# A change to a kernel

A Trainium2 kernel in raw Bass. Each change is traced through the code before it is run; then its result is given, and at the end why.

## The inputs

From the reference program:

~~~python
D_MODEL = 1024
BATCH = 1
SEQ = 512
DEPTH = 2
N_MIXERS = 4
DN_ALPHA = (2.0 * DEPTH) ** 0.25
DN_BETA = (8.0 * DEPTH) ** -0.25
LN_EPS = 1e-5
GDN_HEADS = 8
GDN_DK = D_MODEL // GDN_HEADS
GDN_DV = D_MODEL // GDN_HEADS
GDN_CONV = 4
GDN_CHUNK = 64
RET_HEADS = 4
RET_DK = D_MODEL // RET_HEADS
RET_DV = 2 * D_MODEL // RET_HEADS
RET_CHUNK = 128
RET_ROPE_BASE = 10000.0
GMLP_CHUNK = 128
GMLP_WIDTH = 2 * D_MODEL
GMLP_GROUPS = 8
SB_HEADS = 16
SB_DH = D_MODEL // SB_HEADS
SB_BLOCK = 128
FFN_HIDDEN = ((8 * D_MODEL // 3 + 255) // 256) * 256
FFN_CONV = 3
F32 = jnp.float32
DEPTH_2 = 1
HG_HEADS = 4
HG_HD = 128
HG_WIDTH = HG_HEADS * HG_HD
HG_CHUNK = 64
NSA_HEADS = 8
NSA_KV_HEADS = 2
NSA_HD = 64
NSA_GROUP = NSA_HEADS // NSA_KV_HEADS
NSA_WIDTH = NSA_HEADS * NSA_HD
NSA_KV_WIDTH = NSA_KV_HEADS * NSA_HD
N_BRANCH = 3
CMP_BLOCK = 32
CMP_STRIDE = 16
CMP_HIDDEN = 256
SLC_BLOCK = 64
SLC_TOPK = 16
SLC_Q_CHUNK = 64
WIN = 512
WIN_Q_BLOCK = 128
ROPE_DIM = NSA_HD // 4
def setup_inputs(seed=0):
    out = dict(first_inputs(seed))
    for name, value in second_inputs(seed + 1).items():
        if name != "x":
            out[name + "_2"] = value
    return out
def setup_inputs(seed=0):
    import zlib
    import numpy as np
    out = dict(_drawn_inputs(seed))
    spreads = {}
    factors = {'cond_b': 8.0,
     'ada_b': 4.429,
     'ffn_conv_b': 8.0,
     'gdn_norm_w': 8.0,
     'norm1_g_2': 6.833,
     'hg_norm_g_2': 22.073,
     'q_norm_g_2': 93.804,
     'k_norm_g_2': 30.593,
     'pe_cmp_2': 200.0,
     'norm2_g_2': 20.198,
     'conv_b_2': 20.775}
    for name, (base, spread) in spreads.items():
        noise = np.random.default_rng([zlib.crc32(name.encode()), seed]).standard_normal(out[name].shape)
        drawn = base * np.exp(spread * noise) if base else spread * noise
        out[name] = __import__('jax').numpy.asarray(drawn.astype(out[name].dtype))
    for name, factor in factors.items():
        out[name] = (out[name] * factor).astype(out[name].dtype)
    return out
~~~

## The kernel

This version passes the check below. Parts that the changes do not touch are left out, as marked.

~~~python
from contextlib import ExitStack
import numpy as np
import concourse.bass as bass
from concourse import mybir
ACT = mybir.ActivationFunctionType
ALU = mybir.AluOpType
F32 = mybir.dt.float32
I32 = mybir.dt.int32
AX = mybir.AxisListType.X
P = 128
D = 1024
T = 512
KC = D // P
# ... lines 14 to 34 left out
        self.n, self.plan, self.engine = 0, plan, engine
    def tick(self, *name):
        self.n += 1
        if name:
            self.plan[(self.engine, *name)] = self.n
        return 1
# ... lines 41 to 73 left out
def program(nc, dr, out, plan):
    loads = load_order()
    load_at = {key: n for n, key in enumerate(loads)}
    with ExitStack() as ctx:
# ... lines 78 to 81 left out
        B = [ctx.enter_context(nc.psum_tensor(f"bank{i}", [P, 512], F32)) for i in range(8)]
        B4 = [b[:, :].rearrange("p (i c) -> p i c", c=P) for b in B]
        pe_done, act_done, dve_done, pool_done = (sem(n) for n in ("pe_done", "act_done", "dve_done", "pool_done"))
# ... lines 85 to 97 left out
        PE, AC, DV, PO = (Steps(plan, e) for e in ("pe", "act", "dve", "pool"))
        DONE = {"pe": pe_done, "act": act_done, "dve": dve_done, "pool": pool_done}
        def at(*name):
            return plan.get(name, 1)
# ... lines 102 to 105 left out
        ident = sb("ident", [P, P])
# ... lines 107 to 111 left out
        mod = sb("mod", [P, 3, 48])
        mod1 = sb("mod1", [P, 3, 48])
        ada_b = sb("ada_b", [P, 3, 48])
# ... lines 115 to 136 left out
        def begin(eng, me, stage):
            n = stages.index(stage) if stage in stages else (stages.append(stage) or len(stages) - 1)
            if n and eng is not None:
# ... lines 140 to 143 left out
        def landed(n):
            return 16 * sum(1 for m in range(n % SLOTS, n + 1, SLOTS) if loads[m] != HOLE)
        def before_in_slot(n):
            return n - SLOTS if loads[n - SLOTS] != HOLE else n - 2 * SLOTS
        def slot_of(pe, key):
            n = load_at[key]
            pe.wait_ge(ring_full[n % SLOTS], landed(n))
            return ring[:, n % SLOTS, :]
        def units(pe, key, kc=KC, width=P):
            v = slot_of(pe, key)
            n = min(SLOT // (kc * width), 4)
            return v[:, 0:n * kc * width].rearrange("p (u k n) -> p u k n", u=n, k=kc)
        def used(key):
            PE.mark("used", load_at[key])
        ada_acc = [region(20480 + n * T, 4, P) for n in range(2)]
        late_acc = ada_acc + [sel[:, 0:4, :], sel[:, 4:8, :], wab[:, :, :].rearrange("p (u k) n -> p u (k n)", u=4)]
        LATE = len(late_acc)
# ... lines 161 to 169 stand in the diff
                acc = acc_of(i, 4 * b + g).rearrange("p u c -> p (u c)")
                last = nc.tensor.matmul(ada_bank(b)[32 * g:32 * g + 32, :], ones[:, 0, 0:32], acc, start=True, stop=True)
            last.then_inc(pe_done, PE.tick("ada_sums", i, b))
        def act_ada_rows(act, i, b):
            act.wait_ge(pe_done, at("pe", "ada_sums", i, b))
            nc.scalar.activation(ada_rows(b), ada_bank(b)[:, :], ACT.Copy).then_inc(act_done, AC.tick("ada_rows", i, b))
# ... lines 176 to 188 stand in the diff
        def pe_ada(pe, i, l):
            pe.wait_ge(dve_done, at("dve", "ada", i, l))
            for u in range(4):
                c = 64 + 48 * i + 4 * l + u
                last = nc.tensor.matmul(B[7][:, c:c + 1], ada_acc[l % 2][:, u, :], ones[:, 0, 0:1], start=True, stop=True)
            last.then_inc(pe_done, PE.tick("ada", i, l))
        first_ada = [region(SLOT * n, SLOT) for n in range(3)]
        FIRST = (0, 2, 1, 3)
        FIRST_BANK = (0, 1, 2, 4)
        first_rows = [region(13312 + n * T, T) for n in range(6)]
        c32, e32 = (region(16384 + n * KC * 32, KC, 32) for n in range(2))
        before, bias1 = small[:, 56:64], small[:, 48:56]
        def pe_first_rows(bank, w, vec32):
            for r in range(2):
                for g in range(4):
                    k = 4 * r + g
                    last = nc.tensor.matmul(B4[bank][32 * g:32 * g + 32, :, :], vec32[:, k, :], w[:, :, k, :], start=(r == 0), stop=(r == 1))
            return last
        def pe_first_columns(bank, row):
            for u in range(4):
                last = nc.tensor.transpose(B4[bank][:, u, :], row[:, u * P:(u + 1) * P], ident[:, :])
# ... lines 210 to 239 left out
        def act_first(act):
# ... lines 241 to 252 left out
            act.wait_ge(dve_done, at("dve", "first", "mod", 3))
            for n in (1, 3, 5, 7):
                act.wait_ge(x_in[n // 2], 16)
                nc.scalar.activation(HT[:, n, :], XT[:, n, :], ACT.Identity, scale=mod1[:, 0, 8 + n:9 + n], bias=mod[:, 0, n:n + 1])\
                    .then_inc(act_done, AC.tick("gdn", "input", n))
            AC.mark("end", "cond")
        def dve_first(dve):
# ... lines 260 to 262 left out
            nc.vector.tensor_scalar(bias1, ada_b[:, 0, 8:16], 1.0, None, ALU.add).then_inc(dve_done, DV.tick())
# ... lines 264 to 268 left out
            def modulated(n):
                nc.vector.tensor_scalar(HT[:, n, :], XT[:, n, :], mod1[:, 0, 8 + n:9 + n], mod[:, 0, n:n + 1], ALU.mult, ALU.add)\
                    .then_inc(dve_done, DV.tick("gdn", "input", n))
            total = small[:, 42:46]
            for m, l in enumerate(FIRST):
                c = 4 * l
                dve.wait_ge(pe_done, at("pe", "first", "columns", m))
                if m:
                    dve.wait_ge(dve_done, at("dve", "first", "mod", m - 1))
# ... lines 278 to 281 left out
                else:
                    nc.vector.tensor_tensor(mod[:, 0, c:c + 4], total, ada_b[:, 0, c:c + 4], ALU.add).then_inc(dve_done, DV.tick())
                DV.mark("first", "mod", m)
            dve.wait_ge(dve_done, at("dve", "first", "mod", 3))
# ... lines 286 to 289 left out
        def dve_ada(dve, i, l, k0=0, k1=KC):
# ... lines 291 to 304 left out
            acc = acc_of(i, l)
# ... lines 306 to 351 left out
        def dve_ahead(dve, tag, i, n, bank):
            g = mod1 if i < 2 else mod
# ... lines 354 to 357 left out
        def pe_gdn_out(pe):
# ... lines 359 to 378 left out
            pe_keep_clock(pe, 13)
        def pe_mix_out(pe):
# ... lines 381 to 388 left out
            pe_keep_clock(pe, 9)
        def pe_sums(pe, tag, last_chunk, has_mean, has_squares=True):
            if has_mean:
# ... lines 392 to 396 left out
            if has_mean:
# ... lines 398 to 401 left out
                nc.tensor.matmul(B[3][:, :], ones[:, 1, :], squares[(KC - 1) % 2], start=False, stop=True)\
                    .then_inc(pe_done, PE.tick(tag, "sums", KC - 1))
            PE.mark("end", tag)
        def act_residual(act, tag, order):
            begin(act, "act", tag)
            for m, n in enumerate(order):
                act.wait_ge(dve_done, at("dve", tag, "res", n))
                if m >= 2:
                    act.wait_ge(dve_done, at("dve", tag, "sq_sum", max(m - 2, 1)))
                nc.scalar.activation(squares[m % 2], XT[:, n, :], ACT.Square).then_inc(act_done, AC.tick(tag, "square", m))
            AC.mark("end", tag)
        def pe_keep_clock(pe, n):
            for _ in range(n):
                nc.tensor.matmul(B[6][:, 0:P], ident[:, :], ident[:, :], start=True, stop=True)
        def pe_squares(pe, tag):
            for n in range(KC):
# ... lines 418 to 423 stand in the diff
        def wait_input(pe, norm, k):
            pe.wait_ge(act_done, at("act", norm, "modulated" if norm == "norm4" else "left", k))
        def up_bank(j):
            return B[2 + j] if j in (2, 3) else B[j % 2]
        def up_kept(j):
            if j in (2, 3):
                return wab[:, 4 * (j - 2):4 * (j - 2) + 4, :].rearrange("p k c -> p (k c)")
            return up_m1[j % 2]
        def pe_up(pe, i):
            tag, norm = f"up{i}", ("norm0", "norm2", "norm5")[i]
            begin(None, None, tag)
            def product(j, name, out_, w, x, first, inputs=None):
                for k in range(4):
                    if inputs is not None:
                        wait_input(pe, norm, inputs + k)
                    last = nc.tensor.matmul(out_, w[:, k, :], x[:, k, :], start=(first and k == 0), stop=(k == 3), skip_group_check=not first)
# ... lines 440 to 444 left out
            def m1(j):
# ... lines 446 to 448 left out
                product(j, "M1", Bg[:, 0:TH], A11, HT[:, 0:4, 0:TH], True, 0 if j == 0 else None)
# ... lines 450 to 481 left out
            for j in range(FC):
# ... lines 483 to 490 left out
                if i < 2:
                    for b in range(2):
                        if j == 8 * b + 8:
                            pe_ada_sums(pe, i + 1, b)
                        if j == 8 * b + 9:
                            pe_ada_columns(pe, i + 1, b)
            PE.mark("end", tag)
        def pe_down(pe, i, has_mean, has_squares=True):
# ... lines 499 to 507 left out
            for p in range(KC // 2):
# ... lines 509 to 515 left out
                product(p, "M1", Bg[:, 0:TH], wa[:, 0:KH2, :], lambda k: hidden[:, k, 0:TH], True)
# ... lines 517 to 525 left out
                        ((0, (tag, "T3", 0)), (6, (tag, "T3", 1))) if p == 0 else ())
                if p:
                    m2()
                used(("down", i, 2 * p))
                if p:
                    pe.wait_ge(act_done, at("act", tag, "m7", p))
                    m4()
                pe.wait_ge(dve_done, at("dve", tag, "S1", p))
                pe.wait_ge(dve_done, at("dve", tag, "c11", p))
                product(p, "M5", Bg[:, TH:T], dn_S1, lambda k: dn_T1[:, k, :], True)
                pe.wait_ge(dve_done, at("dve", tag, "S2", p))
                if p:
                    pe.wait_ge(dve_done, at("dve", tag, "U2", p - 1))
                product(p, "M6", B[6][:, 0:TH], dn_S2, lambda k: dn_T2[:, k, :], True, ((0, (tag, "T2")),) if p == 0 else ())
                if p == 0:
                    pe.wait_ge(act_done, at("act", tag, "m7", p))
                    m4()
# ... lines 543 to 555 stand in the diff
            def square(m):
                act.wait_ge(dve_done, at("dve", tag, "res", ORDER[m]))
                if m >= 2:
                    act.wait_ge(dve_done, at("dve", tag, "sq_sum", max(m - 2, 1)))
                nc.scalar.activation(squares[m % 2], XT[:, ORDER[m], :], ACT.Square).then_inc(act_done, AC.tick(tag, "square", m))
            for p in range(KC // 2):
                if p and has_squares:
                    square(2 * p - 2)
                    square(2 * p - 1)
                act.wait_ge(pe_done, at("pe", tag, "M1", p))
                if p == 0:
                    act.wait_ge(dve_done, at("dve", f"up{i}", "U2", FC - 2))
                else:
                    act.wait_ge(dve_done, at("dve", tag, "U2", p - 1))
# ... lines 570 to 577 stand in the diff
            AC.mark("end", tag)
        def down_weights(dve, i, p):
            tag = f"down{i}"
            wa, wb = (ring[:, load_at[("down", i, 2 * p + n)] % SLOTS, 0:FC * P].rearrange("p (k n) -> p k n", n=P) for n in range(2))
            A11, A12, A21, A22 = wa[:, 0:KH2, :], wa[:, KH2:FC, :], wb[:, 0:KH2, :], wb[:, KH2:FC, :]
            def sum_1():
                for n in range(2):
                    x = load_at[("down", i, 2 * p + n)]
                    dve.wait_ge(ring_full[x % SLOTS], landed(x))
                if p == 0:
                    dve.wait_ge(pe_done, at("pe", f"up{i}", "M4", FC - 1))
                nc.vector.tensor_tensor(dn_S1, A21, A22, ALU.add).then_inc(dve_done, DV.tick(tag, "S1", p))
            def sum_3():
                nc.vector.tensor_tensor(A21, A11, A21, ALU.subtract).then_inc(dve_done, DV.tick(tag, "S3", p))
            def first():
                sum_1()
                sum_3()
# ... lines 595 to 607 left out
        def dve_down(dve, i, gate, mi, has_mean, has_squares=True):
            tag = f"down{i}"
            g = mod1 if mi < 2 else mod
            n_sum = [0]
            def add(n, half, src, gated, name=None):
                cols = (slice(0, TH), slice(TH, T), slice(0, T))[half]
                x = XT[:, n, cols]
                if half == 2:
                    x = x.rearrange("p (a t) -> p a t", a=2)
                ins = nc.vector.scalar_tensor_tensor(out=x, in0=src, scalar=g[:, mi, gate + n:gate + n + 1], in1=x, op0=ALU.mult, op1=ALU.add)
                ins.then_inc(dve_done, DV.tick(tag, *name) if name else DV.tick())
            def taken(n):
                m = n_sum[0]
                n_sum[0] += 1
                if has_mean and 0 < m < KC - 1:
                    dve.wait_ge(dve_done, DV.n)
                    nc.vector.tensor_tensor(x_sum, XT[:, ORDER[0], :] if m == 1 else x_sum, XT[:, n, :], ALU.add)\
                        .then_inc(dve_done, DV.tick(tag, "x_sum", m))
            for p in range(KC // 2):
                Bg, Bx, a, b = B[p % 2], B[4 + p % 2], 2 * p, 2 * p + 1
# ... lines 628 to 635 stand in the diff
                dve.wait_ge(pe_done, at("pe", tag, "M2", p))
                if p == 0 and i < 2:
                    dve.wait_ge(pool_done, at("pool", ("norm0", "norm2")[i], "affine"))
                add(a, 0, Bg[:, 0:TH], g, ("c11", p))
                if p == 0:
                    down_weights(dve, i, 0)[1]()
                    dve_tokens(dve, i, 2)
                dve.wait_ge(pe_done, at("pe", tag, "M5", p))
                dve.wait_ge(act_done, at("act", tag, "m7", p))
                nc.vector.tensor_tensor(up_t, Bg[:, TH:T], up_m7, ALU.add).then_inc(dve_done, DV.tick(tag, "t", p))
                dve.wait_ge(dve_done, at("dve", tag, "t", p))
                add(b, 1, up_t, g)
                if p == 0:
                    down_weights(dve, i, 0)[2]()
                if i < 2 and p < 2:
                    dve_ada(dve, i + 1, 10 + p)
                if p + 1 < KC // 2:
# ... lines 653 to 684 left out
        def dve_residual(dve, tag, gate, i, has_mean, order, bank):
            begin(dve, "dve", tag)
            g = mod1 if i < 2 else mod
            ups = {"gdn_out": 0, "mix_out": 2}
            for m, n in enumerate(order):
# ... lines 690 to 693 left out
                if has_mean and 0 < m < KC - 1:
# ... lines 695 to 708 left out
        def dve_combine(dve, which, i, sc, sh, scaled):
            g, b = lnp[:, which, :, 0], lnp[:, which, :, 1]
            if sc is not None:
                dve_modulation(dve, g, b, i, sc, sh)
            if scaled is not None:
                nc.vector.tensor_scalar(comb_v[:, 2, :], g, ALPHA if scaled else 1.0, None, ALU.mult).then_inc(dve_done, DV.tick())
                nc.vector.tensor_scalar(comb_v[:, 3, :], b, ALPHA if scaled else 1.0, None, ALU.mult).then_inc(dve_done, DV.tick())
        def dve_modulation(dve, g, b, i, sc, sh):
# ... lines 717 to 720 left out
            nc.vector.tensor_tensor(comb_v[:, 1, :], comb_v[:, 1, :], mod[:, i, sh:sh + KC], ALU.add).then_inc(dve_done, DV.tick())
        def dve_layer_norm(dve, tag, stats, which, i, sc, sh, scaled):
# ... lines 723 to 742 left out
            for m, part in enumerate(parts):
# ... lines 744 to 748 left out
                nc.vector.tensor_tensor(x, x, wide(rstd, part), ALU.mult).then_inc(dve_done, DV.tick(tag, "normed", c, n0))
                if n1 == n0 + 2:
                    DV.mark(tag, "normed", c, n0 + 1)
# ... lines 752 to 754 left out
        def dve_whole_norm(dve, tag):
# ... lines 756 to 759 left out
            for n in range(KC):
                nc.vector.tensor_tensor(XT[:, n, :], XT[:, n, :], B[2][:, :], ALU.subtract).then_inc(dve_done, DV.tick())
                if n == 3:
                    dve.wait_ge(act_done, at("act", tag, "rstd"))
                    dve.wait_ge(dve_done, DV.n)
                    for m in range(4):
                        nc.vector.tensor_tensor(XT[:, m, :], XT[:, m, :], rstd, ALU.mult).then_inc(dve_done, DV.tick(tag, "normed", m))
                if n > 3:
                    dve.wait_ge(dve_done, DV.n)
                    nc.vector.tensor_tensor(XT[:, n, :], XT[:, n, :], rstd, ALU.mult).then_inc(dve_done, DV.tick(tag, "normed", n))
# ... lines 770 to 776 left out
        def act_layer_norm(act, tag, stats, hooks):
# ... lines 778 to 785 left out
            for c, cols in enumerate(HALVES):
                for n in range(KC):
                    act.wait_ge(dve_done, at("dve", tag, "normed", c, n))
                    nc.scalar.activation(HT[:, n, cols], XT[:, n, cols], ACT.Identity, bias=comb_v[:, 1, n:n + 1], scale=comb_v[:, 0, n:n + 1])\
                        .then_inc(act_done, AC.tick(tag, READY[c], n))
                    if (c, n) in hooks:
                        hooks[(c, n)]()
            AC.mark("end", tag)
        def act_square_norm(act, tag, stats):
            begin(None, None, tag)
            act_root_tables()
            act.wait_ge(pe_done, at("pe", stats, "sums", KC - 1))
            nc.scalar.activation(mean2, B[2][:, :], ACT.Square).then_inc(act_done, AC.tick(tag, "mean2"))
            act.wait_ge(dve_done, at("dve", tag, "var"))
            act_rsqrt(act, rstd, rstd, 4).then_inc(act_done, AC.tick(tag, "rstd"))
            for n in range(KC):
                act.wait_ge(dve_done, at("dve", tag, "normed", n))
                if n >= 2:
# ... lines 804 to 809 stand in the diff
            for n in range(KC):
                pool.wait_ge(act_done, at("act", tag, after, n))
                nc.gpsimd.tensor_scalar(XT[:, n, :], XT[:, n, :], comb_v[:, 2, n:n + 1], comb_v[:, 3, n:n + 1], ALU.mult, ALU.add)\
                    .then_inc(pool_done, PO.tick(tag, "affine", n))
            PO.mark(tag, "affine")
            PO.mark("end", tag)
        def act_rms(act, tag, stats, hooks=None):
            begin(None, None, tag)
            if hooks is None:
                act.wait_ge(pe_done, at("pe", stats, "sums", KC - 1))
                act_rsqrt(act, rstd, B[3][:, :], 5).then_inc(act_done, AC.tick(tag, "rstd"))
                for n in range(KC):
                    act.wait_ge(dve_done, at("dve", tag, "normed", n))
                    nc.scalar.activation(HT[:, n, :], HT[:, n, :], ACT.Identity, bias=comb_v[:, 1, n:n + 1])\
                        .then_inc(act_done, AC.tick(tag, "modulated", n))
            else:
                act_root_tables()
                act.wait_ge(pe_done, at("pe", stats, "sums", KC - 1))
                for c, cols in enumerate(HALVES):
                    act_rsqrt(act, rstd[:, cols], B[3][:, cols], 5).then_inc(act_done, AC.tick(tag, "rstd", c))
                for c, cols in enumerate(HALVES):
                    for n in range(KC):
                        act.wait_ge(dve_done, at("dve", tag, "normed", c, n))
                        nc.scalar.activation(HT[:, n, cols], HT[:, n, cols], ACT.Identity, bias=comb_v[:, 1, n:n + 1])\
                            .then_inc(act_done, AC.tick(tag, READY[c], n))
                        if (c, n) in hooks:
                            hooks[(c, n)]()
            AC.mark("end", tag)
# ... lines 838 to 843 stand in the diff
                for n in range(KC):
                    dve.wait_ge(pool_done, at("pool", affine, "affine", n))
                    nc.vector.scalar_tensor_tensor(out=HT[:, n, :], in0=XT[:, n, :], scalar=comb_v[:, 0, n:n + 1], in1=rstd,
                                                   op0=ALU.mult, op1=ALU.mult).then_inc(dve_done, DV.tick(tag, "normed", n))
            else:
                dve.wait_ge(dve_done, DV.n)
                for c, cols in enumerate(HALVES):
                    dve.wait_ge(act_done, at("act", tag, "rstd", c))
                    for n in range(KC):
                        nc.vector.scalar_tensor_tensor(out=HT[:, n, cols], in0=XT[:, n, cols], scalar=comb_v[:, 0, n:n + 1], in1=rstd[:, cols],
                                                       op0=ALU.mult, op1=ALU.mult).then_inc(dve_done, DV.tick(tag, "normed", c, n))
            DV.mark("end", tag)
        def conv(dve, out_, src, taps, width):
            nc.vector.tensor_scalar(out_, src[:, :], taps(width - 1), None, ALU.mult).then_inc(dve_done, DV.tick())
            for j in range(1, width):
                dve.wait_ge(dve_done, DV.n)
                last = nc.vector.scalar_tensor_tensor(out=out_[:, j:], in0=src[:, 0:T - j], scalar=taps(width - 1 - j), in1=out_[:, j:],
# ... lines 861 to 898 left out
        def dve_up(dve, i):
# ... lines 900 to 942 left out
            for j in range(FC + 1):
# ... lines 944 to 956 left out
                if i < 2 and j in (10, 18):
                    dve_ada_columns(dve, i + 1, (j - 10) // 8)
# ... lines 959 to 979 left out
        def act_keep_m1(act, i, j):
            tag = f"up{i}"
            act.wait_ge(pe_done, at("pe", tag, "M1", j))
# ... lines 983 to 988 left out
        def act_up(act, i):
# ... lines 990 to 1007 left out
            for j in range(FC + 1):
# ... lines 1009 to 1014 left out
                if i < 2 and j in (9, 17):
                    act_ada_rows(act, i + 1, (j - 9) // 8)
# ... lines 1017 to 1020 left out
        def dve_mod(dve, i, c0, c1, l):
            dve.wait_ge(pe_done, at("pe", "ada", i, l))
            nc.vector.tensor_tensor(mod[:, i, c0:c1], B[7][:, 64 + 48 * i + c0:64 + 48 * i + c1], ada_b[:, i, c0:c1], ALU.add)\
                .then_inc(dve_done, DV.tick())
            dve.wait_ge(dve_done, DV.n)
            nc.vector.tensor_scalar(mod1[:, i, c0:c1], mod[:, i, c0:c1], 1.0, None, ALU.add).then_inc(dve_done, DV.tick("mod", i, c1))
# ... lines 1027 to 1052 left out
        GDN_ORDER = ("M1", "M7", "M2", "M4", "M5", "M6", "M3")
# ... lines 1054 to 1061 left out
        def pe_steps(pe, h, s0, s1):
            for s in range(s0, s1):
# ... lines 1064 to 1066 left out
                if name == "M1":
# ... lines 1068 to 1115 left out
        def head_row(h):
            return ident[0:GH, h:h + 1].to_broadcast([GH, P])
        def pe_gdn(pe):
# ... lines 1119 to 1130 left out
            for i in range(NT):
                last = nc.tensor.transpose(B4[3][:, i, :], ROWS[:, i * P:(i + 1) * P], ident[:, :])
# ... lines 1133 to 1158 left out
            def lower(h):
                pe.wait_ge(dve_done, at("dve", "gdn", "L", h))
                for i in range(NT):
                    last = nc.tensor.transpose(B4[4][:, i, :], G["L4"][:, i, :], ident[:, :])
                last.then_inc(pe_done, PE.tick("gdn", "LT", h))
            def qk(h):
# ... lines 1165 to 1168 left out
                last.then_inc(pe_done, PE.tick("gdn", "qk", h))
            def ktok(h):
# ... lines 1171 to 1174 left out
                for i in range(NT):
                    last = nc.tensor.transpose(B4[2][:, i, :], G["ks4"][:, i, :], ident[:, :])
                last.then_inc(pe_done, PE.tick("gdn", "ktok", h))
            def vtok(h):
# ... lines 1179 to 1183 left out
                for i in range(NT):
                    last = nc.tensor.transpose(B4[3][:, i, :], G["vs4"][:, i, :], ident[:, :])
# ... lines 1186 to 1198 left out
            qk(0)
            ktok(0)
            for h in range(GH):
# ... lines 1202 to 1217 left out
                for l in range(1, 7):
# ... lines 1219 to 1245 left out
                    if l < 6 and more:
# ... lines 1247 to 1249 left out
                        for i in range(NT):
                            last = nc.tensor.transpose(B4[6][:, i, :], G["E4"][:, i, :], ident[:, :])
# ... lines 1252 to 1275 left out
                for i in range(1, NT):
# ... lines 1277 to 1288 left out
                    if i == NT - 1:
                        last.then_inc(pe_done, PE.tick("gdn", "o", h))
                        if more:
                            qk(h + 1)
# ... lines 1293 to 1297 left out
        def act_gdn(act):
# ... lines 1299 to 1303 left out
            def keep_m1(h, p):
                act.wait_ge(pe_done, at("pe", "gdn", "M1", h, p))
# ... lines 1306 to 1496 left out
        def dve_gdn(dve):
# ... lines 1498 to 1563 left out
            idb = ident[:, :].rearrange("p (a c) -> p a c", a=1).to_broadcast([P, NT, P])
# ... lines 1565 to 1576 left out
            def inner(h):
                dve.wait_ge(pool_done, at("pool", "gdn", "decay", h, 1))
                dve.wait_ge(pe_done, at("pe", "gdn", "qk", h))
# ... lines 1580 to 1583 left out
            def normed(h):
# ... lines 1585 to 1594 left out
            for h in range(GH):
# ... lines 1596 to 1604 left out
                for l in range(1, 7):
# ... lines 1606 to 1613 left out
                    if more:
# ... lines 1615 to 1644 left out
                        elif l == 5 and h:
                            gated(h - 1)
                            normed(h - 1)
# ... lines 1648 to 1654 left out
                    else:
# ... lines 1656 to 1661 left out
                        if l == 1:
                            dve_taps(dve, h, 2, 3, 4)
                            gated(h - 1)
                            normed(h - 1)
# ... lines 1666 to 1703 left out
            normed(GH - 1)
            dve_mod(dve, 0, 44, 48, 11)
            DV.mark("end", "gdn")
        def pool_gdn(pool):
# ... lines 1708 to 1717 left out
            def others(h, p):
# ... lines 1719 to 1723 left out
                pool.wait_ge(pe_done, at("pe", "gdn", "M1", h, p))
# ... lines 1725 to 1781 left out
        def ret_banks(kind, h):
            return 4 - 4 * (h % 2) if kind == "qk" else 4 * (h % 2)
# ... lines 1784 to 1808 left out
        def pe_out(pe, p, name, fresh=True):
            A11, A12, A21, A22 = out_quarters(p)
            Bg, Bx = out_banks[p]
            if name == "M1":
# ... lines 1813 to 1854 left out
        def pe_ret_out(pe):
# ... lines 1856 to 1864 left out
            pe_out(pe, 3, "M1")
# ... lines 1866 to 1869 left out
            pe_keep_clock(pe, 13)
        def act_keep_out(act, name, p):
            act.wait_ge(pe_done, at("pe", "ret_out", name, p))
            if name == "M1":
# ... lines 1874 to 1880 left out
        def act_ret_out(act):
# ... lines 1882 to 1887 left out
            for p in range(4):
# ... lines 1889 to 1892 left out
                if p == 2:
                    act_keep_out(act, "M1", 3)
# ... lines 1895 to 1907 left out
        def out_second(dve, p):
            A11, A12, A21, A22 = out_quarters(p)
            dve.wait_ge(pe_done, at("pe", "ret_out", "M1", p))
# ... lines 1911 to 2006 left out
        def pe_ret(pe):
# ... lines 2008 to 2015 left out
            def product(kind, h, a, name, out_, A, X, cols, first, fresh=True, inputs=None):
                for k in range(4):
                    if inputs is not None:
# ... lines 2019 to 2021 left out
                        left, right = X[:, k, cols + a * P:cols + (a + 1) * P], A[:, k, :]
                    else:
                        left, right = A[:, k, :], X[:, k, cols:cols + TH]
                    last = nc.tensor.matmul(out_, left, right, start=flag, stop=(k == 3), skip_group_check=not (first and fresh))
                last.then_inc(pe_done, PE.tick("ret", name, kind, h, a))
            def first_products(kind, h):
                key = ("ret_" + kind, h)
                if kind == "v":
                    w = slot_of(pe, key).rearrange("p (k n) -> p k n", k=KC)
                    quarters = [w[:, 0:4, 0:TH]] * 2
                else:
                    w = units(pe, key)
                    quarters = [w[:, 2 * a, 0:4, :] for a in range(2)]
                for a in range(2):
                    if kind == "v" and h:
                        if a == 0:
# ... lines 2038 to 2043 stand in the diff
                key = ("ret_" + kind, h)
                if kind == "v":
                    w = slot_of(pe, key).rearrange("p (k n) -> p k n", k=KC)
                    quarters = [(w[:, 0:4, 0:TH], w[:, 4:8, 0:TH], w[:, 0:4, TH:T], w[:, 4:8, TH:T])] * 2
                else:
                    w = units(pe, key)
                    quarters = [(w[:, 2 * a, 0:4, :], w[:, 2 * a, 4:8, :], w[:, 2 * a + 1, 0:4, :], w[:, 2 * a + 1, 4:8, :]) for a in range(2)]
                new = kind == "qk" and h == 0
                if kind != "v" or h:
                    first_products(kind, h)
                if kind == "qk" and h:
                    mean(h - 1)
                for a in range(2):
                    pe.wait_ge(act_done, at("act", "ret", "m1", kind, h, a))
                    product(kind, h, a, "M2", ret_places(kind, h, a)[0], quarters[a][1], HT[:, 4:8, :], 0, False, inputs=4 if new else None)
                if new:
                    first_products("v", 0)
                for a in range(2):
                    if new:
# ... lines 2063 to 2072 stand in the diff
                    pe.wait_ge(act_done, at("act", "ret", "m7", kind, h, a))
                    product(kind, h, a, "M4", ret_places(kind, h, a)[1], quarters[a][3], ret_T[3], 0, False)
                for a in range(2):
                    pe.wait_ge(dve_done, at("dve", "ret", "S1", kind, h, 1 if kind == "v" else a))
                    product(kind, h, a, "M5", ret_places(kind, h, a)[2], quarters[a][0], ret_T[0], 0, True)
                for a in range(2):
                    if kind == "v":
                        pe.wait_ge(dve_done, at("dve", "ret", "t", kind, h, a))
                    pe.wait_ge(dve_done, at("dve", "ret", "S2", kind, h, 1 if kind == "v" else a))
                    product(kind, h, a, "M6", ret_places(kind, h, a)[3], quarters[a][2], ret_T[1], 0, True, fresh=kind != "v")
                for a in range(2):
                    pe.wait_ge(dve_done, at("dve", "ret", "S4", kind, h, 1 if kind == "v" else a))
                    pe.wait_ge(dve_done, at("dve", "ret", "U2" if kind == "v" else "t", kind, h, a))
                    product(kind, h, a, "M3", ret_places(kind, h, a)[2], quarters[a][1], HT[:, 4:8, :], TH, False)
                used(key)
            products("qk", 0)
            for h in range(RH):
# ... lines 2090 to 2106 left out
                if h + 1 < RH:
                    pe.wait_ge(act_done, at("act", "ret", "gate", h, 3))
                    products("qk", h + 1)
            pe_out(pe, 0, "M1")
            mean(RH - 1)
            pe_out(pe, 1, "M1")
            pe_out(pe, 2, "M1")
# ... lines 2114 to 2117 left out
        def dve_ret(dve):
# ... lines 2119 to 2159 left out
            def rope(h, parts=(0, 2)):
                X = 4 - 4 * (h % 2)
                for n in parts:
# ... lines 2163 to 2166 left out
                    dve.wait_ge(dve_done, at("dve", "ret", "c", "qk", h, n // 2))
# ... lines 2168 to 2185 left out
                dve.wait_ge(act_done, at("act", "ret", "std", h))
                for c in range(4):
                    nc.vector.tensor_tensor(OT_r[:, 4 * h + c, :], OT_r[:, 4 * h + c, :], R["rs"], ALU.mult).then_inc(dve_done, DV.tick())
            def gated(h):
                dve.wait_ge(dve_done, DV.n)
                for c in range(4):
                    last = nc.vector.tensor_tensor(OT_r[:, 4 * h + c, :], OT_r[:, 4 * h + c, :], ret_G[:, c, :], ALU.mult)
                last.then_inc(dve_done, DV.tick("ret", "out", h))
            third_sums("qk", 0)
            dve.wait_ge(act_done, at("act", "norm1", "modulated", 7))
            nc.vector.tensor_tensor(ret_T[2], HR[:, 4:8, :], HR[:, 0:4, :], ALU.subtract).then_inc(dve_done, DV.tick("ret", "T3"))
            nc.vector.tensor_tensor(ret_T[0], HR[:, 0:4, :], HL[:, 0:4, :], ALU.subtract).then_inc(dve_done, DV.tick("ret", "T1"))
            dve.wait_ge(dve_done, at("dve", "ret", "T1"))
            nc.vector.tensor_tensor(ret_T[1], HR[:, 4:8, :], ret_T[0], ALU.subtract).then_inc(dve_done, DV.tick("ret", "T2"))
            dve.wait_ge(dve_done, at("dve", "ret", "T2"))
            nc.vector.tensor_tensor(ret_T[3], HL[:, 4:8, :], ret_T[1], ALU.subtract).then_inc(dve_done, DV.tick("ret", "T4"))
            begin(None, None, "ret")
# ... lines 2203 to 2208 stand in the diff
                X = 4 - 4 * (h % 2)
                if h:
                    rope(h)
                    other_sums("v", h)
                    scaled(h - 1)
                else:
                    rope(h, (0,))
                    other_sums("v", h)
                    rope(h, (2,))
                partial("v", h)
                third_sums("g", h)
                quarters("v", h)
                if h:
                    gated(h - 1)
                dve.wait_ge(ret_tables_in, 48 + 16 * h)
                for j in range(NT):
                    dve.wait_ge(pe_done, at("pe", "ret", "score", h, j))
# ... lines 2226 to 2231 left out
                if h + 1 < RH:
                    third_sums("qk", h + 1)
# ... lines 2234 to 2250 left out
                if h + 1 < RH:
                    other_sums("qk", h + 1)
                    third_sums("v", h + 1)
                    partial("qk", h + 1)
                    quarters("qk", h + 1)
# ... lines 2256 to 2268 left out
            DV.mark("end", "ret")
        def pool_ret(pool):
            begin(pool, "pool", "ret")
            for h in range(RH):
                for n, a, b in ((0, "q1", "q2"), (2, "k1", "k2")):
                    pool.wait_ge(dve_done, at("dve", "ret", "rope", h, n))
                    if h and n == 0:
                        pool.wait_ge(pe_done, at("pe", "ret", "score", h - 1, 3))
                    nc.gpsimd.tensor_tensor(R[a], R["ta"], R["tc"], ALU.subtract)
                    nc.gpsimd.tensor_tensor(R[b], R["tb"], R["td"], ALU.add)\
                        .then_inc(pool_done, PO.tick("ret", "ropeq" if n == 0 else "rope", h))
            PO.mark("end", "ret")
        def act_keep_ret(act, name, kind, h, a, before):
            act.wait_ge(pe_done, at("pe", "ret", name, kind, h, a))
            if before is not None:
                act.wait_ge(dve_done, at("dve", "ret", "c", *before, a))
# ... lines 2285 to 2291 stand in the diff
            act.dma_start(ret_sin, dr["ret_sin"]).then_inc(ret_tables_in, 16)
            def keep(name, kind, h, before):
                for a in range(2):
                    act_keep_ret(act, name, kind, h, a, before)
            def squares_of(h):
                for c in range(4):
                    act.wait_ge(dve_done, at("dve", "ret", "centred", h, c))
                    if c >= 2:
                        act.wait_ge(dve_done, at("dve", "ret", "sq_taken", h, 1))
                    nc.scalar.activation(R[f"sq{c % 2}"], OT_r[:, 4 * h + c, :], ACT.Square).then_inc(act_done, AC.tick("ret", "sq", h, c))
            def root(h):
                act_root_tables()
                act.wait_ge(pe_done, at("pe", "ret", "var", h))
                act_rsqrt(act, R["rs"], B[5 - 4 * (h % 2)][:, :], 5).then_inc(act_done, AC.tick("ret", "std", h))
            keep("M7", "qk", 0, None)
            for h in range(RH):
# ... lines 2308 to 2312 left out
                keep("M1", "v", h, ("qk", h))
# ... lines 2314 to 2316 left out
                keep("M7", "v", h, ("qk", h))
                keep("M1", "g", h, ("v", h))
# ... lines 2319 to 2327 left out
                if h + 1 < RH:
                    keep("M1", "qk", h + 1, ("g", h))
                else:
                    act_keep_out(act, "M1", 0)
                squares_of(h)
                if h + 1 < RH:
                    keep("M7", "qk", h + 1, ("g", h))
                else:
                    act_keep_out(act, "M1", 1)
                    act_keep_out(act, "M1", 2)
# ... lines 2338 to 2481 left out
        def pe_hg(pe):
# ... lines 2483 to 2485 left out
            for h in range(HH):
                for t, (kind, x) in enumerate(TASKS):
# ... lines 2488 to 2502 left out
                    elif kind == "kd":
                        pe.wait_ge(dve_done, at("dve", "hg", "q", h, t))
                        for i in range(NT):
                            last = nc.tensor.transpose(B4[3][:, i, :], tiles(HP[t % 3])[:, i, :], ident[:, :])
# ... lines 2507 to 2710 left out
        def pe_nsa(pe):
# ... lines 2712 to 2742 left out
            def rotate(n):
                pe.wait_ge(dve_done, at("dve", "nsa", "normed", n))
# ... lines 2745 to 2753 left out
            for kv in (1, 0):
# ... lines 2755 to 2757 left out
                for hc in range(2):
                    for m in range(2):
                        last = nc.tensor.matmul(B[6][:, (2 * kv + hc) * 2 * NCMP:(2 * kv + hc + 1) * 2 * NCMP],
                                                SIL[CMP_ROWS[0], 2 * kv + m, hc * P:(hc + 1) * P], ident[CMP_ROWS[0], CMP_ROWS[0]],
# ... lines 2762 to 2808 left out
            for n, (r, b, i) in enumerate(ITEMS):
                if n + 2 < len(ITEMS):
                    scores(n + 2)
                for g in range(NG):
# ... lines 2813 to 2818 left out
                    for j in range(NT if b == 0 else i + 1):
                        if b == 0:
                            last = nc.tensor.transpose(B4[2 + g][0:NCMP, j, :], Pn[n % 3][:, 4 * g + j, 0:NCMP], ident[:, :])
                        else:
                            last = nc.tensor.transpose(B4[2 + g][:, j, :], Pn[n % 3][:, 4 * g + j, :], ident[:, :])
# ... lines 2824 to 2828 left out
        def act_nsa(act):
            begin(act, "act", "nsa")
            act_root_tables()
            for n, c in enumerate(NORMED):
# ... lines 2833 to 2836 left out
                if n >= 2:
                    act.wait_ge(dve_done, at("dve", "nsa", "normed", n - 2))
# ... lines 2839 to 2880 left out
        def dve_nsa(dve):
# ... lines 2882 to 2921 left out
            def normed(n):
                c = NORMED[n]
                dve.wait_ge(act_done, at("act", "nsa", "std", n))
                nc.vector.scalar_tensor_tensor(out=NX[:, c, :], in0=NX[:, c, :], scalar=gvec[:, 8 + GAIN[c]:9 + GAIN[c]], in1=rsn[n % 2],
                                               op0=ALU.mult, op1=ALU.mult).then_inc(dve_done, DV.tick("nsa", "normed", n))
# ... lines 2927 to 2933 left out
            for n in range(len(NORMED) - 1):
                normed(n)
# ... lines 2936 to 2940 left out
            normed(len(NORMED) - 1)
# ... lines 2942 to 2994 left out
        def _(pe):
# ... lines 2996 to 3009 left out
            begin(None, None, "norm3"); PE.mark("end", "norm3")
            begin(None, None, "norm4")
            pe_squares(pe, "norm4")
            pe_keep_clock(pe, 11)
# ... lines 3014 to 3020 left out
        def _(sp):
# ... lines 3022 to 3028 left out
            for n in issued:
                key = loads[n]
                if n == 1:
                    table("ident", ident, vectors_in)
                    table("ada_b", ada_b, vectors_in)
# ... lines 3034 to 3065 left out
        def _(act):
# ... lines 3067 to 3080 left out
            act_square_norm(act, "norm3", "down1")
# ... lines 3082 to 3095 left out
        def _(dve):
# ... lines 3097 to 3113 left out
            dve_layer_norm(dve, "norm3", "down1", 3, 2, None, None, False)
            dve_rms(dve, "norm4", 4, 8, 0, "norm3")
# ... lines 3116 to 3122 left out
        def _(pool):
# ... lines 3124 to 3136 left out
            pool_layer_norm(pool, "norm3", "square")
# ... lines 3138 to 3146 left out
def tables():
# ... lines 3148 to 3152 left out
    t = {"ident": np.eye(P, dtype=f), "maskL": low, "maskU": upp}
# ... lines 3154 to 3164 left out
    last = np.arange(NCMP) * CS + CB - 1
# ... lines 3166 to 3189 left out
def layout(x):
# ... lines 3191 to 3194 left out
    for k in ("ident", "maskL", "maskU", "causal", "ones", "comb", "headsum", "rot", "cmask", "ret_cos", "ret_sin", "ret_D"):
        A[k] = t[k]
    A["ada_b"] = np.stack([cols(x["ada_b"][0]), cols(x["ada_b"][1]), cols(x["b_ada_2"][0])], 1)
# ... lines 3198 to 3275 left out
~~~

## The check

Each version is built for the chip and then run in the instruction-level simulator with its race detector on. The run must end, and the outputs must be finite and agree with the reference within bounds. A version can fail by a data race, a semaphore race, a deadlock, NaN or inf, wrong values, a read of memory that it has not written, or a refusal by the build. The simulator fills memory that was never written with NaN and refuses most reads of bytes that still belong to an earlier tile.

## Change 1, to the kernel above

~~~diff
--- before.py
+++ after.py
@@ -161,9 +161,11 @@
         def acc_of(i, l):
             return late_acc[l % LATE] if i else ada_acc[l % 2]
         def ada_rows(b):
-            return acc_of(1, 4 * b + 3).rearrange("p u c -> p (u c)")
+            return acc_of(1, 4 * b + (3 if b < 2 else 1)).rearrange("p u c -> p (u c)")
         def ada_bank(b):
-            return B[6] if b < 2 else B[2]
+            return B[6] if b < 2 else B[1]
+        def ada_turned(b):
+            return B4[7] if b < 2 else B4[2]
         def pe_ada_sums(pe, i, b):
             for g in range(4):
                 pe.wait_ge(dve_done, at("dve", "ada", i, 4 * b + g))
@@ -176,13 +178,13 @@
         def pe_ada_columns(pe, i, b):
             pe.wait_ge(act_done, at("act", "ada_rows", i, b))
             for u in range(4):
-                last = nc.tensor.transpose(B4[7][:, u, :], ada_rows(b)[:, u * P:(u + 1) * P], ident[:, :])
+                last = nc.tensor.transpose(ada_turned(b)[:, u, :], ada_rows(b)[:, u * P:(u + 1) * P], ident[:, :])
             last.then_inc(pe_done, PE.tick("ada_columns", i, b))
         def dve_ada_columns(dve, i, b):
             dve.wait_ge(pe_done, at("pe", "ada_columns", i, b))
             for g in range(4):
                 c = 16 * b + 4 * g
-                nc.vector.tensor_tensor(mod[:, i, c:c + 4], B4[7][:, :, 32 * g], ada_b[:, i, c:c + 4], ALU.add).then_inc(dve_done, DV.tick())
+                nc.vector.tensor_tensor(mod[:, i, c:c + 4], ada_turned(b)[:, :, 32 * g], ada_b[:, i, c:c + 4], ALU.add).then_inc(dve_done, DV.tick())
             dve.wait_ge(dve_done, DV.n)
             c = 16 * b
             nc.vector.tensor_scalar(mod1[:, i, c:c + 16], mod[:, i, c:c + 16], 1.0, None, ALU.add).then_inc(dve_done, DV.tick("mod", i, c + 16))
@@ -418,6 +420,9 @@
                 pe.wait_ge(act_done, at("act", "norm3", "square", n))
                 nc.tensor.matmul(B[3][:, :], ones[:, 1, :], squares[n % 2], start=(n == 0), stop=(n == KC - 1))\
                     .then_inc(pe_done, PE.tick(tag, "sums", n))
+                if n == 5:
+                    pe.wait_ge(dve_done, at("dve", "norm3", "normed", KC - 1))
+                    pe_ada_columns(pe, 2, 2)
             PE.mark("end", tag)
         HALVES = (slice(0, TH), slice(TH, T))
         READY = ("left", "modulated")
@@ -543,13 +548,10 @@
                 pe.wait_ge(dve_done, at("dve", tag, "t", p))
                 pe.wait_ge(dve_done, at("dve", tag, "S4", p))
                 product(p, "M3", Bg[:, TH:T], dn_S4, lambda k: hidden[:, KH2 + k, TH:T], False)
-                if i < 2 and p == 1:
-                    pe_ada_sums(pe, i + 1, 2)
-                if i < 2 and p == 2:
-                    pe_ada_columns(pe, i + 1, 2)
             pe_sums(pe, tag, ORDER[-1], has_mean, has_squares)
-            if has_mean:
-                pe_keep_clock(pe, 13 if i == 0 else 24)
+            if i < 2:
+                pe_ada_sums(pe, i + 1, 2)
+                pe_keep_clock(pe, 1 if i == 0 else 5)
         def act_down(act, i, has_squares=True):
             tag = f"down{i}"
             begin(None, None, tag)
@@ -570,8 +572,6 @@
                 nc.scalar.activation(up_m1[0], B[p % 2][:, 0:TH], ACT.Copy).then_inc(act_done, AC.tick(tag, "m1", p))
                 act.wait_ge(pe_done, at("pe", tag, "M7", p))
                 nc.scalar.activation(up_m7, B[4 + p % 2][:, 0:TH], ACT.Copy).then_inc(act_done, AC.tick(tag, "m7", p))
-                if i < 2 and p == 2:
-                    act_ada_rows(act, i + 1, 2)
             if has_squares:
                 square(KC - 2)
                 square(KC - 1)
@@ -628,8 +628,6 @@
                 if p:
                     down_weights(dve, i, p)[1]()
                     down_weights(dve, i, p)[2]()
-                if i < 2 and p == 3:
-                    dve_ada_columns(dve, i + 1, 2)
                 if has_squares and p:
                     dve_square_sum(dve, tag, 2 * p - 2)
                     dve_square_sum(dve, tag, 2 * p - 1)
@@ -804,6 +802,8 @@
                     act.wait_ge(pe_done, at("pe", "norm4", "sums", n - 2))
                 nc.scalar.activation(squares[n % 2], XT[:, n, :], ACT.Square, bias=comb_v[:, 3, n:n + 1], scale=comb_v[:, 2, n:n + 1])\
                     .then_inc(act_done, AC.tick(tag, "square", n))
+                if n == 2:
+                    act_ada_rows(act, 2, 2)
             AC.mark("end", tag)
         def pool_layer_norm(pool, tag, after="modulated"):
             begin(None, None, tag)
@@ -838,6 +838,8 @@
         def dve_rms(dve, tag, which, sc, sh, affine=None):
             begin(None, None, tag)
             dve_combine(dve, which, 2, sc, sh, None)
+            if affine is not None:
+                dve_ada_columns(dve, 2, 2)
             if affine is not None:
                 dve.wait_ge(act_done, at("act", tag, "rstd"))
                 dve.wait_ge(dve_done, DV.n)
@@ -2038,6 +2040,8 @@
                             pe.wait_ge(dve_done, at("dve", "ret", "centred", h - 1, 3))
                         else:
                             pe.wait_ge(act_done, at("act", "ret", "std", h - 1))
+                    if kind == "v" and h == 0 and a == 1:
+                        pe.wait_ge(act_done, at("act", "ada_rows", 1, 2))
                     product(kind, h, a, "M1", ret_places(kind, h, a)[0], quarters[a], HT[:, 0:4, :], 0, True,
                             inputs=0 if kind == "qk" and h == 0 else None)
             def products(kind, h):
@@ -2063,10 +2067,14 @@
                         pe.wait_ge(dve_done, at("dve", "ret", "T3"))
                     if kind == "v":
                         pe.wait_ge(act_done, at("act", "ret", "v", h, a))
+                        if h == 0:
+                            pe.wait_ge(dve_done, at("dve", "mod", 1, 48))
                     pe.wait_ge(dve_done, at("dve", "ret", "S3", kind, h, 1 if kind == "v" else a))
                     product(kind, h, a, "M7", ret_places(kind, h, a)[1], quarters[a][2], ret_T[2], 0, True)
                 if kind == "qk" and h:
                     variance(h - 1)
+                if new:
+                    pe_ada_columns(pe, 1, 2)
                 for a in range(2):
                     if new:
                         pe.wait_ge(dve_done, at("dve", "ret", "T4"))
@@ -2203,6 +2211,7 @@
             dve.wait_ge(ret_tables_in, 32)
             other_sums("qk", 0)
             third_sums("v", 0)
+            dve_ada_columns(dve, 1, 2)
             partial("qk", 0)
             quarters("qk", 0)
             for h in range(RH):
@@ -2285,7 +2294,8 @@
             src, dst = (ret_places(kind, h, a)[0], ret_m1[a]) if name == "M1" else (ret_places(kind, h, a)[1], ret_m7[a])
             nc.scalar.activation(dst, src, ACT.Copy).then_inc(act_done, AC.tick("ret", name.lower(), kind, h, a))
         def ret_hooks(act):
-            return {(0, 5): lambda: act_keep_ret(act, "M1", "qk", 0, 0, None), (0, 7): lambda: act_keep_ret(act, "M1", "qk", 0, 1, None)}
+            return {(0, 5): lambda: act_keep_ret(act, "M1", "qk", 0, 0, None), (0, 7): lambda: act_keep_ret(act, "M1", "qk", 0, 1, None),
+                    (1, 1): lambda: act_ada_rows(act, 1, 2)}
         def act_ret(act):
             begin(None, None, "ret")
             act.dma_start(ret_cos, dr["ret_cos"]).then_inc(ret_tables_in, 16)
~~~

### Trace

1. Hunks, in order.
   - `ada_rows(2)` moves from accumulator l=11 to l=9. `ada_bank(2)` moves from B[2] to B[1]. New `ada_turned(2)` is B4[2] instead of B4[7].
   - Both columns functions use `ada_turned`.
   - `pe_squares` gains, at n == 5, a DVE wait and `pe_ada_columns(2, 2)`.
   - `pe_down` drops its in-loop sums and columns, does the sums after `pe_sums`, and issues 1 or 5 keep-clock matmuls.
   - `act_down` loses its rows call and `dve_down` its columns call.
   - `act_square_norm` gains rows at n == 2; `dve_rms` gains columns before its rstd wait.
   - Ret: PE waits on rows before v M1 a=1 and on `("mod", 1, 48)` before v M7; PE columns come after qk M7; DVE columns come after `third_sums("v", 0)`; an ACT hook at (1,1) does the rows.

2. Which bytes hold the rows? `late_acc` has 2 + 2 + 1 = 5 entries, so LATE = 5. For b=2 the sums read l = 8, 9, 10, 11, slots 3, 4, 0, 1. Rows now use l=9, slot 4, which is `wab`. Its view is four units of 128, flattened to 512 columns, the width of B[1] and of the four transposes. The rows overwrite an accumulator the sums read, but `act.wait_ge(pe_done, at("pe", "ada_sums", i, b))` precedes the write. For b<2 nothing changes: slots 3 and 2.

3. Is B[1] free when the sums run at the end of down? Trip p=3 uses `B[p % 2]` = B[1], with M3 in its right half. `pe_sums` ends with squares sum KC-1; square 7 follows `dve.res` waits for every chunk of ORDER, so the drains of p=3 have finished. ACT's `m1` copy of B[1] is earlier, since M3 depends on that chain. The four sums write partitions 0-31, 32-63, 64-95, 96-127, each `start=True, stop=True`. The Trainium skill's PSUM page makes zero regions per bank and quadrant, so none clears another. B[1] is ordered.

4. `PE.mark("end", tag)` is inside `pe_sums`, so the sums now come after the mark. Could the next stage overwrite slots 0 and 1, the regions at 20480, too early? In ret, DVE's T3 waits for `norm1 modulated 7`. The ACT hook at (1,1) comes before that modulation and waits for `ada_sums`, so T1 to T4 are later than the sums. ACT's M1 keeps follow PE products issued after the sums; the tensor engine page says matmuls complete in program order. The ret table DMAs printed in `act_ret` follow the whole norm. The SP-side loads are in left-out lines, which decide nothing here.

5. The removed in-loop block took with it the rows wait and columns wait inside down. Does anything in down still need `mod` columns 32-47 of i+1? `dve_down(i)` uses its own `mi` gate. The next norm takes sc=8 and sh=0 in the printed `norm4` call. For i=1, columns 32-47 are now written early in `dve_ret`; for i=2, in `norm4`.

6. Ret, ACT order: hooks (0,5), (0,7), then (1,1). PE order: qk M1, qk M2, v M1, qk M7, columns, qk M4. Can the new PE wait before v M1 a=1 close a cycle? It needs ACT to reach (1,1). ACT needs qk M1 for a=0 and 1, both earlier on PE and fed by `left` chunks 0-3, plus `normed` from DVE and `ada_sums`. None needs v M1. No cycle.

7. Which bank does v M1 use? `ret_banks("v", 0)` gives 4 * 0 = 0 and `ret_banks("qk", 0)` gives 4. So qk uses 4-7 and v 0-3. The body of `ret_places` is left out; the guards agree with M1 in banks 0 and 1. With a=1 in B[1], the rows read is closed by the added wait.

8. Is B[2] free for `pe_ada_columns(1, 2)`? It held the mean of down0, read by norm1. qk M7 for h=0 waits `at("dve", "ret", "T3")`, and T3 follows ACT's last modulation and all of DVE's norm1 work. The columns come after that in PE order. They also wait on the rows, which fill `wab` first. Both write and read are ordered.

9. DVE side: T3, T1, T2, T4 are before the `begin`; then `other_sums("qk", 0)`, `third_sums("v", 0)`, columns, `partial`. Does PE need anything later than this point to emit the columns? qk M7 needs S3 of qk and T3, both earlier. v M1 needs ACT rows. No cycle. The next PE write of B[2], in v, comes after a wait for `mod 1 48`, a name ticked once, by `dve_ada_columns(1, 2)` with c = 32 + 16. Further, qk M3 waits on DVE `t`, from `partial`, after the columns. So even products after qk are behind the read of B[2].

10. Norm4, trips: ACT square 0, 1, then square 2 waits sums 0, then rows, then square 3 waits sums 1, up to square 7 waiting on sums 5. PE does sums 0 to 5, whose increment is issued before the new waits, then waits for `norm3 normed 7`, then rows. ACT's rows need only the `ada_sums` of down1, earlier on PE. DVE's normed 7 needs rstd, earlier on ACT. PE resumes with squares 6 and 7. This closes without a loop.

11. B[2] there: `dve_whole_norm` subtracts B[2] for n=0..7, then emits normed 7. The new wait on normed 7 thus covers every DVE read. ACT's `mean2` read precedes DVE's var and so normed too. The B[3] accumulation stays open across the transposes, but those target another bank.

12. Who next writes B[1], B[2] and `wab` after norm4? The keep-clock matmuls touch B[6]. Inputs of hg wait on `modulated`, which follows DVE's normed of norm4, which follows `dve_ada_columns(2, 2)` in DVE program order on a cumulative count. B[1] was read before PE's columns. The DVE columns end with a `DV.n` wait before mod1, and `dve_rms` waits `DV.n` again.

13. `wab` after norm1: its later writers include `dve_ada(2, 4)` and the kept M1 of up1. DVE has waited for PE columns before any later DVE write, and up1 is far behind. Calls of `dve_ada(2, ...)` in left-out lines before that point are not shown. Slot 3, `sel`, is read later than before; no printed line rewrites it between.

14. Legality: transposes of fp32 into PSUM, ACT reading PSUM and writing SBUF, DVE with one PSUM input. All are legal. `affine is not None` confines the norm4 columns to one call, so the ticks stay unique.

15. Forecast: no fault follows from the printed lines. The riskiest new access is the ACT read of B[1] across the start of ret, closed by the wait on `ada_rows` before v M1 a=1. Residual doubt rests on `ret_places`, `sel` and region reuse in left-out lines. The version should pass.

Verdict before the run: it passes the check (chance of passing: 79 in 100).

### Result

The version passed the check.

## Why change 1 passed

A near version failed with a data race:

~~~text
PsumBankConflict: PSUM bank conflict (core 0): PE WRITE(bank1) and the earlier Activation READ(bank1) both use PSUM bank 1, partitions 0-31, and nothing orders them: the earlier instruction is Activation instruction #515 and engine PE is only synchronized with Activation instructions through #512.
Prior Instruction I-10834 : ACT Activation wait:S[pe_done]>=616 out=[dt.float32@wab_set:[[512, 128], [1, 512]]] in=[dt.float32@bank1_set:[[512, 128], [1, 512]], 0, 1, 0] func=ActivationFunctionType.Copy  update:S[act_done]++1
[cut]
~~~

From that version to this one:

~~~diff
--- before.py
+++ after.py
@@ -2041,4 +2041,6 @@
                         else:
                             pe.wait_ge(act_done, at("act", "ret", "std", h - 1))
+                    if kind == "v" and h == 0 and a == 1:
+                        pe.wait_ge(act_done, at("act", "ada_rows", 1, 2))
                     product(kind, h, a, "M1", ret_places(kind, h, a)[0], quarters[a], HT[:, 0:4, :], 0, True,
                             inputs=0 if kind == "qk" and h == 0 else None)
~~~

The tightest place is the reuse of bank 1 at the start of ret. `ada_bank(2)` is now `B[1]`, and ACT drains it in hook `(1, 1)` of norm1. `ret_banks("v", 0)` starts at bank 0, so the second v M1 product likely writes bank 1. In the near version, PE issues that product before any printed wait that reaches the drain.

In the near version, PE's latest relevant ACT wait is for qk's second `m1` keep, hook `(0, 7)`. Counting ACT increments on from there gives modulated chunks 0 and 1 of the second half, then the rows drain. If the keep is #512, the drain is #515. That matches the message: PE is "only synchronized with Activation instructions through #512" and the read is #515, from bank 1 into `wab`. The part of the message shown does not name the PE instruction. The only lines that differ are a wait ahead of v M1 with a = 1, and with it the conflict is gone, so the conflicting write is that product or one issued after it.

This version adds `pe.wait_ge(act_done, at("act", "ada_rows", 1, 2))` before exactly that product. The deciding rule comes from the message, and the Trainium skill's PSUM page agrees: two engines on one bank and quadrant must be ordered. The wait closes no cycle, since ACT reaches the drain needing only PE work issued earlier. How a chip behaves was not run.

The trace in hindsight. Step 7 decided it: it placed v M1 with a = 1 in bank 1 and named the added wait as the closing line, and step 15 ranked that access riskiest. Step 6 showed that the wait cannot deadlock. 

Step 7's banks for M1 rested on the left-out body of `ret_places`; the message supports bank 1 for the conflicting PE write. Step 4's claim that the left-out SP-side loads decide nothing, step 9's source of `t`, step 12's inputs of hg, step 13's next writers of `wab` and `sel`, and step 14's single norm4 call also leaned on left-out lines. The pass shows only that the checker found no fault there.

To carry over. When an accumulator drain is moved into the next stage and given another PSUM bank, find that stage's first matmul into the bank and check that an explicit wait before it reaches the drain's own increment, not just an earlier one on the same semaphore.
